# A change to a kernel

A Trainium2 kernel in Tile. Each change is traced through the code before it is run; then its result is given, and at the end why.

## The inputs

From the reference program:

~~~python
D_MODEL = 1024
BATCH = 1
SEQ = 256
DEPTH = 2
N_MIXERS = 4
RMS_EPS = 1e-6
ROPE_THETA = 500000.0
ROPE_FRACTION = 4
A_HEADS = 8
A_HEAD_DIM = D_MODEL // A_HEADS
MOBA_BLOCK = 256
MOBA_TOPK = 3
MOBA_QCHUNK = 16
B_HEADS = 8
B_HEAD_DIM = D_MODEL // (2 * B_HEADS)
B_QBLOCK = 128
SUBLN_EPS = 1e-5
C_WIDTH = D_MODEL
C_BLOCKS = 8
C_BLOCK_DIM = C_WIDTH // C_BLOCKS
C_CONV = 4
LRU_C = 8.0
D_HEADS = 4
D_QK_DIM = D_MODEL // D_HEADS
D_V_DIM = 2 * D_QK_DIM
RET_CHUNK = 128
RET_THETA = 10000.0
GN_EPS = 1e-5
D_FF = 2816
FFN_CONV = 3
kernel_name = "hybrid_moba_diffattn_rglru_retention_trunk"
~~~

The reference program's inputs, by name, type and shape:

~~~text
x: float32 [1, 256, 1024]
norm_mix_g: float32 [2, 1024]
norm_ffn_g: float32 [2, 1024]
norm_final_g: float32 [1024]
a_w_in: float32 [1, 1024, 3072]
a_w_out: float32 [1, 1024, 1024]
b_w_in: float32 [1, 1024, 3072]
b_w_out: float32 [1, 1024, 1024]
b_lam_q1: float32 [1, 64]
b_lam_k1: float32 [1, 64]
b_lam_q2: float32 [1, 64]
b_lam_k2: float32 [1, 64]
b_subln_g: float32 [1, 128]
c_w_in: float32 [0, 1024, 2048]
c_conv_w: float32 [0, 4, 1024]
c_conv_b: float32 [0, 1024]
c_w_a: float32 [0, 8, 128, 128]
c_b_a: float32 [0, 8, 128]
c_w_x: float32 [0, 8, 128, 128]
c_b_x: float32 [0, 8, 128]
c_lambda: float32 [0, 1024]
c_w_out: float32 [0, 1024, 1024]
d_w_in: float32 [0, 1024, 6144]
d_gn_g: float32 [0, 2048]
d_w_out: float32 [0, 2048, 1024]
ffn_w_in: float32 [2, 1024, 5632]
ffn_conv_w: float32 [2, 3, 2816]
ffn_conv_b: float32 [2, 2816]
ffn_w_out: float32 [2, 2816, 1024]
~~~

## The kernel

This version passes the check below.

~~~python
import math
from contextlib import ExitStack
import concourse.bass as bass
import concourse.tile as tile
from concourse import mybir
from concourse._compat import with_exitstack
from concourse.masks import make_identity
F32 = mybir.dt.float32
F32R = mybir.dt.float32r
AF = mybir.ActivationFunctionType
ALU = mybir.AluOpType
PSUM = bass.MemoryType.PSUM
D = 1024
S = 256
NT = S // 128
KT = D // 128
DEPTH = 2
D_FF = 2816
NP = D_FF // 256
RMS_EPS = 1e-6
SUBLN_EPS = 1e-5
LAM_INIT = 0.8 - 0.6 * math.exp(-0.3)
NEG = -1e30
CH = 2048
PER_LAYER = 16 + 3 * NP
ROT = (16, 8)
PRE = 10
@with_exitstack
def tile_trunk(
    ctx: ExitStack,
    tc: tile.TileContext,
    x: bass.AP,
    wts: bass.AP,
    gains: bass.AP,
    conv: bass.AP,
    lams: bass.AP,
    subln: bass.AP,
    rope: bass.AP,
    out: bass.AP,
):
    nc = tc.nc
    const = ctx.enter_context(tc.tile_pool(name="const", bufs=1))
    wpool = ctx.enter_context(tc.tile_pool(name="wpool", bufs=5))
    work = ctx.enter_context(tc.tile_pool(name="work", bufs=2))
    psum = ctx.enter_context(tc.tile_pool(name="psum", bufs=4, space=PSUM))
    ctx.enter_context(tc.manual_schedule())
    def acc():
        return psum.tile([128, 512], F32, name="acc")
    def wk():
        return psum.tile([128, 512], F32, name="wk")
    def arena(shape, dt=F32):
        t = work.tile([128, 1024], F32, name="arena", bufs=10)
        n = 1
        for s in shape:
            n *= s
        t = t[:, :n]
        if dt != F32:
            t = t.bitcast(dt)
        letters = "abcd"[:len(shape)]
        pat = f"p ({' '.join(letters)}) -> p {' '.join(letters)}"
        return t.rearrange(pat, **{c: s for c, s in zip(letters[:-1], shape[:-1])})
    h = [const.tile([128, D], F32, name=f"h{t}") for t in range(NT)]
    for i in range(2):
        nc.sync.dma_start(h[0][:, i * 512:(i + 1) * 512], x[0:128, i * 512:(i + 1) * 512])
    g_tiles = {}
    def load_gain(i):
        row = work.tile([1, D], F32, name="grow", bufs=1)
        nc.sync.dma_start(row, gains[i:i + 1, :])
        g_tiles[i] = work.tile([128, D], F32, name="gain", bufs=2)
        nc.gpsimd.partition_broadcast(g_tiles[i], row)
    cm05 = const.tile([128, 4], F32, name="cm05")
    nc.gpsimd.memset(cm05, -0.5)
    warm = const.tile([128, 4], F32, name="warm")
    nc.scalar.activation(warm, cm05, AF.Exp)
    ident = const.tile([128, 128], F32, name="ident")
    make_identity(nc, ident)
    load_gain(0)
    raws, WH, WL = {}, {}, {}
    n_chunks = DEPTH * PER_LAYER
    state = {"dma": 0, "split": 0}
    def dma_upto(n):
        while state["dma"] <= min(n, n_chunks - 1):
            c = state["dma"]
            r = wpool.tile([128, CH], F32, name="raw", bufs=3)
            if c < 2:
                for i in range(2):
                    nc.sync.dma_start(r[:, i * 1024:(i + 1) * 1024], wts[c, :, i * 1024:(i + 1) * 1024])
                    if c == 0 and i == 0:
                        nc.sync.dma_start(h[1], x[128:256, :])
            else:
                nc.sync.dma_start(r, wts[c])
            raws[c] = r
            state["dma"] += 1
    def split_upto(n):
        while state["split"] < min(n, 2 * n_chunks):
            c, i = divmod(state["split"], 2)
            if i == 0:
                dma_upto(c)
                WH[c] = wpool.tile([128, CH], F32R, name="wh")
                WL[c] = wpool.tile([128, CH], F32R, name="wl")
            s = slice(i * 1024, (i + 1) * 1024)
            r = raws[c][:, s]
            nc.scalar.copy(WH[c][:, s], r)
            nc.vector.tensor_tensor(WL[c][:, s], r, WH[c][:, s].bitcast(F32), op=ALU.subtract)
            state["split"] += 1
            if i == 1:
                raws.pop(c)
                dma_upto(c + 3)
    def pump(c):
        return [(2, lambda: split_upto(2 * c + 1)), (14, lambda: split_upto(2 * c + 2))]
    dma_upto(1)
    mask = const.tile([128, 384], F32, name="mask")
    nc.gpsimd.memset(mask, 0.0)
    for s in (0, 256):
        nc.gpsimd.affine_select(out=mask[:, s:s + 128], in_=mask[:, s:s + 128],
                                compare_op=ALU.is_ge, fill=NEG, base=0,
                                pattern=[[-1, 128]], channel_multiplier=1)
    rope_t = const.tile([128, 192], F32, name="rope")
    nc.sync.dma_start(rope_t, rope)
    conv_t = const.tile([128, DEPTH, 2 * NP, 4], F32, name="conv")
    nc.sync.dma_start(conv_t, conv)
    sub_t = const.tile([128, 1], F32, name="sub")
    nc.sync.dma_start(sub_t, subln)
    lam_t = const.tile([128, 4, 64], F32, name="lamv")
    nc.sync.dma_start(lam_t, bass.AP(tensor=lams.tensor, offset=lams.offset,
                                       ap=[[0, 128], [64, 4], [1, 64]]))
    nlam = const.tile([128, 1], F32, name="nlam")
    gs = const.tile([128, 1], F32, name="gs")
    def lam_setup():
        lp = work.tile([128, 64], F32, name="lp", bufs=1)
        ls = work.tile([128, 2], F32, name="ls", bufs=1)
        for i in range(2):
            nc.vector.tensor_tensor(lp, lam_t[:, 2 * i], lam_t[:, 2 * i + 1], op=ALU.mult)
            nc.vector.reduce_sum(ls[:, i:i + 1], lp, axis=mybir.AxisListType.X)
        le = work.tile([128, 2], F32, name="le", bufs=1)
        nc.scalar.activation(le, ls, AF.Exp)
        nc.vector.scalar_tensor_tensor(nlam, le[:, 1:2], -LAM_INIT, le[:, 0:1],
                                       op0=ALU.add, op1=ALU.subtract)
        nc.vector.tensor_scalar(gs, sub_t, 1.0 - LAM_INIT, None, op0=ALU.mult)
    xh = const.tile([128, NT, KT, 128], F32R, name="xh")
    xl = const.tile([128, NT, KT, 128], F32R, name="xl")
    st = {}
    def stats(t, i):
        if i == 0:
            st[t] = (work.tile([128, D], F32, name="hn"), work.tile([128, 4], F32, name="st"))
        hn, s = st[t]
        c = slice(i * 512, (i + 1) * 512)
        nc.scalar.activation(hn[:, c], h[t][:, c], AF.Square, scale=1.0 / 32.0,
                             accum_out=s[:, i:i + 1])
    def normalise(t, gi):
        hn, s = st[t]
        nc.vector.scalar_tensor_tensor(s[:, 2:3], s[:, 0:1], RMS_EPS, s[:, 1:2],
                                       op0=ALU.add, op1=ALU.add)
        nc.gpsimd.tensor_tensor(s[:, 3:4], s[:, 2:3], cm05[:, 0:1], op=ALU.pow)
        for i in range(2):
            c = slice(i * 512, (i + 1) * 512)
            nc.vector.scalar_tensor_tensor(hn[:, c], h[t][:, c], s[:, 3:4], g_tiles[gi][:, c],
                                           op0=ALU.mult, op1=ALU.mult)
    def norm_t(t, i):
        hn, _ = st[t]
        p = wk()
        for k in range(4):
            nc.tensor.transpose(p[:, k * 128:(k + 1) * 128],
                                hn[:, (4 * i + k) * 128:(4 * i + k + 1) * 128], ident)
        p = p.rearrange("p (k q) -> p k q", k=4)
        ks = slice(4 * i, 4 * i + 4)
        nc.scalar.copy(xh[:, t, ks], p)
        nc.vector.tensor_tensor(xl[:, t, ks], p, xh[:, t, ks].bitcast(F32), op=ALU.subtract)
    def mm(o, l, r, start, stop):
        return lambda: nc.tensor.matmul(o, l, r() if callable(r) else r, start=start, stop=stop)
    def passes(n, lh, ll, rh, rl):
        return ([(k, lh, rh) for k in range(n)] + [(k, lh, rl) for k in range(n)]
                + [(k, ll, rh) for k in range(n)])
    def run(main, smalls=()):
        n = len(main)
        at = {}
        for pos, f in smalls:
            at.setdefault(min(pos, n), []).append(f)
        for i in range(n + 1):
            for f in at.get(i, []):
                f()
            if i < n:
                main[i]()
    def proj(o, c0, t):
        r = []
        for ph in range(3):
            for k in range(KT):
                l = (xh, xh, xl)[ph][:, t, k]
                w = (WH, WL, WH)[ph][c0 + k // 4]
                r.append(mm(o, l, w[:, (k % 4) * 512:(k % 4 + 1) * 512],
                            ph == 0 and k == 0, ph == 2 and k == KT - 1))
        return r
    def proj_part(o, c, k0, t, first, last):
        r = []
        for ph in range(3):
            for k in (k0, k0 + 1):
                l = (xh, xh, xl)[ph][:, t, 4 * (c % 2) + k]
                w = (WH, WL, WH)[ph]
                r.append(mm(o, l, lambda w=w, k=k: w[c][:, k * 512:(k + 1) * 512], first and ph == 0 and k == k0,
                            last and ph == 2 and k == k0 + 1))
        return r
    def mixer(layer, base):
        hd = 128 if layer == 0 else 64
        nh = 512 // hd
        half = ROT[layer]
        scale = hd ** -0.5
        o0 = 0 if layer == 0 else 128
        cc = rope_t[:, o0:o0 + 4 * half].rearrange("p (t i e) -> p t i e", t=2, i=2)
        ss = rope_t[:, o0 + 4 * half:o0 + 8 * half].rearrange("p (t i e) -> p t i e", t=2, i=2)
        fill = {}
        tr = {}
        vs = {}
        pt = {}
        oT = {}
        rot = {}
        def evac_qk(p, kind, hf, t):
            pv = p.rearrange("p (n e) -> p n e", n=nh)
            q = work.tile([128, nh, hd], F32, name="qsb", bufs=3)
            pr = pv[:, :, :2 * half].rearrange("p n (i e) -> p n i e", i=2)
            t1 = work.tile([128, nh, 2, half], F32, name="rp1", bufs=1)
            t2 = work.tile([128, nh, 2, half], F32, name="rp2", bufs=1)
            nc.scalar.copy(q[:, :, 2 * half:], pv[:, :, 2 * half:])
            nc.vector.tensor_tensor(t1, pr, cc[:, t, None].to_broadcast([128, nh, 2, half]), op=ALU.mult)
            for i in range(2):
                nc.vector.tensor_tensor(t2[:, :, i], pr[:, :, 1 - i],
                                        ss[:, t, i, None].to_broadcast([128, nh, half]), op=ALU.mult)
            nc.vector.tensor_tensor(q[:, :, :2 * half].rearrange("p n (i e) -> p n i e", i=2),
                                    t1, t2, op=ALU.add)
            rot[kind, hf, t] = q
        def trans(kind, hf, t):
            q = rot.pop((kind, hf, t)).rearrange("p n e -> p (n e)")
            if t == 0:
                tr[kind, hf] = arena([NT, 4, 128])
            p = wk()
            for k in range(4):
                nc.tensor.transpose(p[:, k * 128:(k + 1) * 128], q[:, k * 128:(k + 1) * 128], ident)
            nc.scalar.copy(tr[kind, hf][:, t], p.rearrange("p (k q) -> p k q", k=4))
        def evac_v(p, hf, t):
            if t == 0:
                vs[hf] = arena([NT, 512])
            nc.scalar.copy(vs[hf][:, t], p)
        maps = 1 if layer == 0 else 2
        probs = {}
        def scores(hh):
            hf, hl = divmod(hh, 4)
            q, k = tr["q", hf], tr["k", hf]
            es = []
            sm = work.tile([128, 4, 2 * maps], F32, name="smx", bufs=3)
            for m in range(maps):
                r = slice(m * hd, (m + 1) * hd) if maps == 2 else slice(0, 128)
                p = wk()
                for b, (tq, tk) in enumerate(((0, 0), (1, 0), (1, 1))):
                    nc.tensor.matmul(p[:, b * 128:(b + 1) * 128], q[r, tq, hl], k[r, tk, hl],
                                     start=True, stop=True)
                s = work.tile([128, 384], F32, name="sc", bufs=4)
                for tq in range(2):
                    c = slice(0, 128) if tq == 0 else slice(128, 384)
                    i = 2 * m + tq
                    nc.vector.tensor_tensor_reduce(s[:, c], p[:, c], mask[:, c], 1.0, NEG,
                                                   op0=ALU.add, op1=ALU.max,
                                                   accum_out=sm[:, 0, i:i + 1])
                es.append(s)
            nc.vector.tensor_scalar(sm[:, 1], sm[:, 0], -scale, None, op0=ALU.mult)
            for m in range(maps):
                for tq in range(2):
                    c = slice(0, 128) if tq == 0 else slice(128, 384)
                    i = 2 * m + tq
                    nc.scalar.activation(es[m][:, c], es[m][:, c], AF.Exp, bias=sm[:, 1, i:i + 1],
                                         scale=scale, accum_out=sm[:, 2, i:i + 1])
            probs[hh] = (es, sm)
        def weigh(hh):
            es, sm = probs[hh]
            nc.vector.reciprocal(sm[:, 3], sm[:, 2])
            if maps == 2:
                nc.vector.tensor_scalar(sm[:, 3, 2:4], sm[:, 3, 2:4], nlam, None, op0=ALU.mult)
            for tq in range(2):
                c = slice(0, 128) if tq == 0 else slice(128, 384)
                if maps == 1:
                    nc.vector.tensor_scalar(es[0][:, c], es[0][:, c], sm[:, 3, tq:tq + 1], None,
                                            op0=ALU.mult)
                else:
                    nc.vector.tensor_scalar(es[1][:, c], es[1][:, c], sm[:, 3, 2 + tq:3 + tq], None,
                                            op0=ALU.mult)
                    nc.vector.scalar_tensor_tensor(es[0][:, c], es[0][:, c], sm[:, 3, tq:tq + 1],
                                                   es[1][:, c], op0=ALU.mult, op1=ALU.add)
        def trans_p(hh):
            es, _ = probs.pop(hh)
            if hh % 2 == 0:
                pt[hh // 2] = arena([2, 384])
            p = wk()
            for b in range(3):
                nc.tensor.transpose(p[:, b * 128:(b + 1) * 128], es[0][:, b * 128:(b + 1) * 128], ident)
            nc.scalar.copy(pt[hh // 2][:, hh % 2], p[:, :384])
        def oT_of(hf):
            if hf not in oT:
                oT[hf] = (arena([NT, 4, 128], F32R), arena([NT, 4, 128], F32R))
            return oT[hf]
        def av_a(pair):
            hf = pair // 2
            v = vs[hf]
            p = wk()
            for j in range(2):
                hl = (2 * pair + j) % 4
                P = pt[pair][:, j]
                vv = [v[:, t, hl * 128:(hl + 1) * 128] for t in range(2)]
                o = p[:, j * 256:(j + 1) * 256]
                nc.tensor.matmul(o[:, 0:128], vv[0], P[:, 0:128], start=True, stop=True)
                nc.tensor.matmul(o[:, 128:256], vv[0], P[:, 128:256], start=True, stop=False)
                nc.tensor.matmul(o[:, 128:256], vv[1], P[:, 256:384], start=False, stop=True)
            oh, ol = oT_of(hf)
            k = (2 * pair) % 4
            pv = p.rearrange("p (j t q) -> p t j q", j=2, t=2)
            nc.scalar.copy(oh[:, :, k:k + 2], pv)
            nc.vector.tensor_tensor(ol[:, :, k:k + 2], pv, oh[:, :, k:k + 2].bitcast(F32),
                                    op=ALU.subtract)
        on = {}
        def av_b(hf, t):
            v = vs[hf]
            p = wk()
            for hl in range(4):
                P = pt[2 * hf + hl // 2][:, hl % 2]
                vv = [v[:, i, hl * 128:(hl + 1) * 128] for i in range(2)]
                o = p[:, hl * 128:(hl + 1) * 128]
                if t == 0:
                    nc.tensor.matmul(o, P[:, 0:128], vv[0], start=True, stop=True)
                else:
                    nc.tensor.matmul(o, P[:, 128:256], vv[0], start=True, stop=False)
                    nc.tensor.matmul(o, P[:, 256:384], vv[1], start=False, stop=True)
            o = work.tile([128, 4, 128], F32, name="qsb", bufs=3)
            s = work.tile([128, 3, 4], F32, name="sub")
            nc.scalar.activation(o.rearrange("p n e -> p (n e)"), p, AF.Square, scale=128 ** -0.5)
            nc.vector.reduce_sum(s[:, 0], o, axis=mybir.AxisListType.X)
            nc.vector.tensor_scalar(s[:, 1], s[:, 0], SUBLN_EPS, None, op0=ALU.add)
            nc.gpsimd.tensor_tensor(s[:, 2], s[:, 1], cm05, op=ALU.pow)
            nc.vector.tensor_tensor(o, p.rearrange("p (n e) -> p n e", n=4),
                                    s[:, 2, :, None].to_broadcast([128, 4, 128]), op=ALU.mult)
            on[hf, t] = o
        def trans_o(hf, t):
            o = on.pop((hf, t))
            oh, ol = oT_of(hf)
            p = wk()
            for k in range(4):
                nc.tensor.transpose(p[:, k * 128:(k + 1) * 128], o[:, k], ident)
            pv = p.rearrange("p (k q) -> p k q", k=4)
            nc.scalar.activation(oh[:, t], pv, AF.Copy, scale=gs)
            nc.vector.scalar_tensor_tensor(ol[:, t], pv, gs, oh[:, t].bitcast(F32),
                                           op0=ALU.mult, op1=ALU.subtract)
        def ev(time, f, *a):
            sl = int(time)
            fill.setdefault(sl, []).append((int((time - sl) * 24), lambda: f(*a)))
        for i, kind in enumerate("qk"):
            for hf in range(2):
                for t in range(2):
                    ev(4 * hf + 2 * i + t + 1.7, trans, kind, hf, t)
        starts = ((5.05, 5.55, 6.05, 6.55, 9.05, 9.5, 10.0, 10.5) if layer == 0 else
                  (5.05, 6.0, 7.0, 8.0, 9.05, 9.7, 10.4, 11.05))
        for hh, s in enumerate(starts):
            ev(s, scores, hh)
            ev(s + 0.46, weigh, hh)
            ev(s + 0.92, trans_p, hh)
        if layer == 0:
            for i, s in enumerate((10.6, 11.0, 12.3, 12.6)):
                ev(s, av_a, i)
        else:
            for t in range(2):
                ev(10.35 + 0.3 * t, av_b, 0, t)
                ev(11.25 + 0.3 * t, trans_o, 0, t)
                ev(12.35 + 0.3 * t, av_b, 1, t)
                ev(13.25 + 0.3 * t, trans_o, 1, t)
        order = [("q", 0), ("k", 0), ("q", 1), ("k", 1), ("v", 0), ("v", 1)]
        slot = 0
        def evac(p, kind, hf, t):
            return lambda: evac_v(p, hf, t) if kind == "v" else evac_qk(p, kind, hf, t)
        if layer == 0:
            ps = [acc(), acc()]
            main = []
            for c in range(2):
                for t in range(2):
                    for k in (0, 2):
                        main += proj_part(ps[t], c, k, t, c == 0 and k == 0, c == 1 and k == 2)
            sm = [(12, lambda: norm_t(1, 0)), (12, lambda: norm_t(1, 1)),
                  (12, lambda: split_upto(4)), (18, lambda: split_upto(5)),
                  (24, lambda: split_upto(6)), (30, lambda: split_upto(7)),
                  (36, evac(ps[0], "q", 0, 0)), (37, lambda: split_upto(8)), (44, lambda: split_upto(9))]
            sm += [(p + 24, f) for p, f in fill.get(1, [])]
            run(main, sm)
            load_gain(1)
            fill.setdefault(2, []).insert(0, (0, evac(ps[1], "q", 0, 1)))
            fill[2].append((12, lam_setup))
        for i, (kind, hf) in enumerate(order):
            for t in range(2):
                if layer or slot > 1:
                    if slot == 0:
                        sm = [(17, lambda: norm_t(1, 0)), (21, lambda: norm_t(1, 1))]
                    else:
                        sm = fill.get(slot, [])
                    p = acc()
                    run(proj(p, base + 2 * i, t), pump(base + 2 * i + 3 + t) + sm)
                    if slot == 0:
                        load_gain(2 * layer + 1)
                    fill.setdefault(slot + 1, []).insert(0, (0, evac(p, kind, hf, t)))
                slot += 1
        b = base + 12
        po = {}
        def part(hf, t, n, lo):
            oh, ol = oT[lo]
            c = b + 2 * lo + n
            r = []
            for ph in range(3):
                for k in range(4):
                    r.append(mm(po[t, n], (oh, oh, ol)[ph][:, t, k],
                                (WH, WL, WH)[ph][c][:, k * 512:(k + 1) * 512],
                                lo == 0 and ph == 0 and k == 0, lo == 1 and ph == 2 and k == 3))
            return r
        for n in range(2):
            for t in range(2):
                po[t, n] = acc()
            run(part(0, 0, n, 0) + part(0, 1, n, 0), fill.get(slot, []) + pump(b + n + 4))
            slot += 1
        split_upto(2 * (b + 6) + 2)
        tail(lambda t: part(1, t, 0, 1), lambda t: part(1, t, 1, 1), po, 2 * layer + 1)
    def tail(m0, m1, po, gi):
        run(m0(0) + m1(0), [(12, lambda: add_h(0, 0, po[0, 0]))])
        add_h(0, 1, po[0, 1])
        normalise(0, gi)
        run(m0(1) + m1(1), [(12, lambda: add_h(1, 0, po[1, 0]))]
            + ([(16, lambda: norm_t(0, 0)), (20, lambda: norm_t(0, 1))] if gi < 2 * DEPTH else []))
        add_h(1, 1, po[1, 1])
        normalise(1, gi)
    def add_h(t, n, p):
        c = slice(n * 512, (n + 1) * 512)
        nc.vector.tensor_tensor(h[t][:, c], p, h[t][:, c], op=ALU.add)
        stats(t, n)
    def ffn(layer, base):
        gi = 2 * layer + 1
        def chunk(j, what):
            return base + 3 * j + (0, 1, 2)[what]
        G = {}
        def first_pair(t):
            p = acc()
            r = []
            for u in range(2):
                for ph in range(3):
                    for k in range(KT):
                        r.append(mm(p[:, u * 256:(u + 1) * 256], (xh, xh, xl)[ph][:, t, k],
                                    (WH, WL, WH)[ph][chunk_of[0, u]][:, k * 256:(k + 1) * 256],
                                    ph == 0 and k == 0, ph == 2 and k == KT - 1))
            return p, r
        def form_b(j, u):
            p = wk()
            c = chunk_of[j, u]
            r = []
            for b in range(2):
                for ph in range(3):
                    for k in range(KT):
                        w = (WH, WL, WH)[ph][c].rearrange("p (k b f) -> p k b f", k=KT, b=2)
                        r.append(mm(p[:, b * 256:(b + 1) * 256], w[:, k, b],
                                    (xh, xh, xl)[ph][:, :, k],
                                    ph == 0 and k == 0, ph == 2 and k == KT - 1))
            return p, r
        def post_gate(j, p):
            y = work.tile([128, 2, 256], F32, name="qsb", bufs=3)
            for b in range(2):
                cw = conv_t[:, layer, 2 * j + b]
                pb = p[:, b * 256:(b + 1) * 256]
                nc.scalar.activation(y[:, b], pb, AF.Identity, bias=cw[:, 3:4], scale=cw[:, 2:3])
                for s in (1, 2):
                    nc.vector.scalar_tensor_tensor(y[:, b, s:], pb[:, :256 - s], cw[:, 2 - s:3 - s],
                                                   y[:, b, s:], op0=ALU.mult, op1=ALU.add)
            nc.scalar.activation(y, y, AF.Silu)
            G[j] = y
        def post_up(j, p):
            y = G[j]
            nc.vector.tensor_tensor(y, y, p.rearrange("p (b q) -> p b q", b=2), op=ALU.mult)
            g = arena([2, 2, 256], F32R)
            nc.scalar.copy(g[:, 0], y)
            nc.vector.tensor_tensor(g[:, 1], y, g[:, 0].bitcast(F32), op=ALU.subtract)
            G[j] = g
        po = {}
        def outp(j, t, n):
            g = G[j]
            c = chunk_of[j, 2]
            r = []
            for ph in range(3):
                for k in range(2):
                    r.append(mm(po[t, n], g[:, (0, 0, 1)[ph], k, t * 128:(t + 1) * 128],
                                (WH, WL, WH)[ph][c][:, k * 1024 + n * 512:k * 1024 + (n + 1) * 512],
                                j == 0 and ph == 0 and k == 0, j == NP - 1 and ph == 2 and k == 1))
            return r
        seq = ffn_order()
        chunk_of = {key: base + i for i, key in enumerate(seq)}
        tok = {}
        tok[0], r = first_pair(0)
        run(r, [(36, lambda: norm_t(1, 0)), (41, lambda: norm_t(1, 1))])
        split_upto(2 * (base + 4) + 2)
        load_gain(gi + 1)
        pg = wk()
        pu = wk()
        def turn(t):
            for u, p in enumerate((pg, pu)):
                for b in range(2):
                    nc.tensor.transpose(p[:, b * 256 + t * 128:b * 256 + (t + 1) * 128],
                                        ts[t][:, u * 256 + b * 128:u * 256 + (b + 1) * 128], ident)
        ts = {}
        def evac_tok(t):
            ts[t] = work.tile([128, 512], F32, name="qsb", bufs=3)
            nc.scalar.copy(ts[t], tok[t])
        evac_tok(0)
        tok[1], r = first_pair(1)
        run(r, [(24, lambda: turn(0))])
        evac_tok(1)
        split_upto(2 * (base + 5) + 2)
        p, r = form_b(1, 0)
        def both():
            turn(1)
            post_gate(0, pg)
            post_up(0, pu)
        run(r, [(16, both)])
        post_gate(1, p)
        split_upto(2 * (base + 6) + 2)
        p, r = form_b(1, 1)
        run(r)
        post_up(1, p)
        for t in range(2):
            for n in range(2):
                po[t, n] = acc()
        for j in range(2, NP):
            for u in range(2):
                split_upto(2 * (chunk_of[j, u] + 3) + 2)
                p, r = form_b(j, u)
                run(r)
                (post_gate if u == 0 else post_up)(j, p)
                if u == 0:
                    split_upto(2 * (chunk_of[j, u] + 4) + 2)
                    r = []
                    for t in range(2):
                        for n in range(2):
                            r += outp(j - 2, t, n)
                    run(r)
        split_upto(2 * (base + len(seq) + 2) + 2)
        tail(lambda t: outp(NP - 2, t, 0) + outp(NP - 1, t, 0),
             lambda t: outp(NP - 2, t, 1) + outp(NP - 1, t, 1), po, gi + 1)
    def finish():
        for t in range(NT):
            for i in range(2):
                c = slice(i * 512, (i + 1) * 512)
                nc.sync.dma_start(out[t * 128:(t + 1) * 128, c], st[t][0][:, c])
    w = wk()
    for i in range(PRE):
        nc.tensor.transpose(w[:, :128], ident, ident)
    stats(0, 0)
    stats(0, 1)
    normalise(0, 0)
    split_upto(1)
    norm_t(0, 0)
    norm_t(0, 1)
    stats(1, 0)
    stats(1, 1)
    normalise(1, 0)
    split_upto(2)
    for layer in range(DEPTH):
        base = layer * PER_LAYER
        mixer(layer, base)
        ffn(layer, base + 16)
    finish()
def ffn_order():
    seq = [(0, 0), (0, 1), (1, 0), (1, 1)]
    for j in range(2, NP):
        seq += [(j, 0), (j - 2, 2), (j, 1)]
    seq += [(NP - 2, 2), (NP - 1, 2)]
    return seq
def kernel(**inputs):
    import numpy as np
    import concourse.bacc as _bacc
    import concourse.tile as _tile
    from concourse.bass_utils import run_bass_kernel_spmd as _run
    a = {n: np.ascontiguousarray(np.asarray(v)) for n, v in inputs.items()}
    f = np.float32
    chunks = []
    def rows(w):
        return w.reshape(-1, 128, w.shape[1]).transpose(1, 0, 2)
    for layer, m in enumerate("ab"):
        w = a[f"{m}_w_in"][0]
        for part, hf in ((0, 0), (1, 0), (0, 1), (1, 1), (2, 0), (2, 1)):
            c = rows(w[:, part * D + hf * 512:part * D + (hf + 1) * 512])
            chunks += [c[:, 0:4], c[:, 4:8]]
        w = a[f"{m}_w_out"][0]
        for k in range(2):
            for n in range(2):
                chunks.append(rows(w[k * 512:(k + 1) * 512, n * 512:(n + 1) * 512]))
        wi, wo = a["ffn_w_in"][layer], a["ffn_w_out"][layer]
        for j, u in ffn_order():
            s = slice(j * 256, (j + 1) * 256)
            if u == 2:
                chunks.append(rows(wo[s]))
            else:
                chunks.append(rows(wi[:, u * D_FF:(u + 1) * D_FF][:, s]))
    wts = np.stack([c.reshape(128, CH) for c in chunks])
    gains = np.stack([a["norm_mix_g"][0], a["norm_ffn_g"][0], a["norm_mix_g"][1], a["norm_ffn_g"][1],
                      a["norm_final_g"]])
    conv = np.concatenate([a["ffn_conv_w"], a["ffn_conv_b"][:, None]], axis=1)
    conv = np.ascontiguousarray(conv.reshape(DEPTH, 4, 2 * NP, 128).transpose(3, 0, 2, 1))
    lams = np.stack([a[f"b_lam_{n}"][0] for n in ("q1", "k1", "q2", "k2")])
    subln = np.ascontiguousarray(a["b_subln_g"][0][:, None])
    tables = []
    for half in ROT:
        inv = f(500000.0) ** (-np.arange(0, 2 * half, 2, dtype=f) / f(2 * half))
        ang = np.arange(S, dtype=f)[:, None] * inv.astype(f)[None, :]
        cos = np.cos(ang.astype(np.float64)).astype(f)
        sin = np.sin(ang.astype(np.float64)).astype(f)
        for pair in ((cos, cos), (-sin, sin)):
            t = np.stack(pair, axis=1).reshape(NT, 128, 2 * half).transpose(1, 0, 2)
            tables.append(t.reshape(128, -1))
    rope = np.ascontiguousarray(np.concatenate(tables, axis=1))
    arrays = {"x": a["x"][0], "wts": wts, "gains": gains, "conv": conv, "lams": lams,
              "subln": subln, "rope": rope}
    nc = _bacc.Bacc("TRN2", target_bir_lowering=False, num_devices=1)
    feed, args = {}, []
    for name, v in arrays.items():
        v = np.ascontiguousarray(v)
        feed[f"in_{name}_dram"] = v
        args.append(nc.dram_tensor(f"in_{name}_dram", v.shape, mybir.dt.from_np(v.dtype),
                                   kind="ExternalInput").ap())
    args.append(nc.dram_tensor("out_0_dram", (S, D), F32, kind="ExternalOutput").ap())
    with _tile.TileContext(nc) as tc:
        tile_trunk(tc, *args)
    r = _run(nc, [feed], core_ids=[0])
    return np.asarray(r.results[0]["out_0_dram"]).reshape(1, S, D)
~~~

## The check

Each version is built for the chip and then run in the instruction-level simulator with its race detector on. The run must end, and the outputs must be finite and agree with the reference within bounds. A version can fail by a data race, a semaphore race, a deadlock, NaN or inf, wrong values, a read of memory that it has not written, or a refusal by the build. The simulator fills memory that was never written with NaN and refuses most reads of bytes that still belong to an earlier tile. Tile gives a tile its slot at its first write; tiles of one tag take their slots in the order in which the code first writes them, while other ready work may be reordered; a deadlock over slots is found when the kernel is built. The race detector takes semaphore waits and drains, with what follows from them, as order. Queue order serves between TensorE's matmuls and transposes, except in the row-tile case below; on another engine it does not order a compute instruction's write after an earlier compute instruction's read, whatever the distance. It also counts as data races, when nothing orders them, two engines on one PSUM bank and 32-partition quadrant, reads included; two matmuls from different row tiles of one tiling mode into one bank and quadrant; and two Pool instructions in which different Q7 cores both read or both write the same 16 partitions, the cores being counted from each operand's start partition. A wait on an engine's compute instruction covers its earlier compute instructions. Most reads of SBUF or PSUM bytes last written under another tensor's name are refused, padding included.

## Change 1, to the kernel above

~~~diff
--- before.py
+++ after.py
@@ -24,7 +24,7 @@
 CH = 2048
 PER_LAYER = 16 + 3 * NP
 ROT = (16, 8)
-PRE = 10
+PRE = 22
 @with_exitstack
 def tile_trunk(
     ctx: ExitStack,
@@ -60,13 +60,14 @@
         pat = f"p ({' '.join(letters)}) -> p {' '.join(letters)}"
         return t.rearrange(pat, **{c: s for c, s in zip(letters[:-1], shape[:-1])})
     h = [const.tile([128, D], F32, name=f"h{t}") for t in range(NT)]
-    for i in range(2):
-        nc.sync.dma_start(h[0][:, i * 512:(i + 1) * 512], x[0:128, i * 512:(i + 1) * 512])
     g_tiles = {}
+    def load_x(t, i):
+        c = slice(i * 512, (i + 1) * 512)
+        nc.sync.dma_start(h[t][:, c], x[t * 128:(t + 1) * 128, c])
     def load_gain(i):
-        row = work.tile([1, D], F32, name="grow", bufs=1)
+        row = work.tile([128, D], F32, name="junk", bufs=1)[0:1]
         nc.sync.dma_start(row, gains[i:i + 1, :])
-        g_tiles[i] = work.tile([128, D], F32, name="gain", bufs=2)
+        g_tiles[i] = work.tile([128, D], F32, name="gain", bufs=1)
         nc.gpsimd.partition_broadcast(g_tiles[i], row)
     cm05 = const.tile([128, 4], F32, name="cm05")
     nc.gpsimd.memset(cm05, -0.5)
@@ -75,18 +76,23 @@
     ident = const.tile([128, 128], F32, name="ident")
     make_identity(nc, ident)
     load_gain(0)
+    load_x(0, 0)
     raws, WH, WL = {}, {}, {}
     n_chunks = DEPTH * PER_LAYER
     state = {"dma": 0, "split": 0}
     def dma_upto(n):
         while state["dma"] <= min(n, n_chunks - 1):
             c = state["dma"]
-            r = wpool.tile([128, CH], F32, name="raw", bufs=3)
-            if c < 2:
+            r = wpool.tile([128, CH], F32, name="raw", bufs=2)
+            if c == 0:
+                for i in range(4):
+                    nc.sync.dma_start(r[:, i * 512:(i + 1) * 512], wts[c, :, i * 512:(i + 1) * 512])
+                    if i == 1:
+                        load_x(1, 0)
+            elif c == 1:
                 for i in range(2):
+                    load_x(i, 1)
                     nc.sync.dma_start(r[:, i * 1024:(i + 1) * 1024], wts[c, :, i * 1024:(i + 1) * 1024])
-                    if c == 0 and i == 0:
-                        nc.sync.dma_start(h[1], x[128:256, :])
             else:
                 nc.sync.dma_start(r, wts[c])
             raws[c] = r
@@ -98,10 +104,12 @@
                 dma_upto(c)
                 WH[c] = wpool.tile([128, CH], F32R, name="wh")
                 WL[c] = wpool.tile([128, CH], F32R, name="wl")
-            s = slice(i * 1024, (i + 1) * 1024)
-            r = raws[c][:, s]
-            nc.scalar.copy(WH[c][:, s], r)
-            nc.vector.tensor_tensor(WL[c][:, s], r, WH[c][:, s].bitcast(F32), op=ALU.subtract)
+            n = 512 if c == 0 else 1024
+            for s in range(i * 1024, (i + 1) * 1024, n):
+                s = slice(s, s + n)
+                r = raws[c][:, s]
+                nc.scalar.copy(WH[c][:, s], r)
+                nc.vector.tensor_tensor(WL[c][:, s], r, WH[c][:, s].bitcast(F32), op=ALU.subtract)
             state["split"] += 1
             if i == 1:
                 raws.pop(c)
@@ -140,22 +148,27 @@
     xh = const.tile([128, NT, KT, 128], F32R, name="xh")
     xl = const.tile([128, NT, KT, 128], F32R, name="xl")
     st = {}
+    def cols(i):
+        return slice(i * 512, (i + 1) * 512)
+    def start_norm(t):
+        st[t] = (work.tile([128, D], F32, name="hn"), work.tile([128, 4], F32, name="st"))
     def stats(t, i):
-        if i == 0:
-            st[t] = (work.tile([128, D], F32, name="hn"), work.tile([128, 4], F32, name="st"))
-        hn, s = st[t]
-        c = slice(i * 512, (i + 1) * 512)
-        nc.scalar.activation(hn[:, c], h[t][:, c], AF.Square, scale=1.0 / 32.0,
-                             accum_out=s[:, i:i + 1])
-    def normalise(t, gi):
-        hn, s = st[t]
+        junk = work.tile([128, D], F32, name="junk", bufs=1)[:, cols(i)]
+        nc.scalar.activation(junk, h[t][:, cols(i)], AF.Square, scale=1.0 / 32.0,
+                             accum_out=st[t][1][:, i:i + 1])
+    def rstd(t):
+        s = st[t][1]
         nc.vector.scalar_tensor_tensor(s[:, 2:3], s[:, 0:1], RMS_EPS, s[:, 1:2],
                                        op0=ALU.add, op1=ALU.add)
         nc.gpsimd.tensor_tensor(s[:, 3:4], s[:, 2:3], cm05[:, 0:1], op=ALU.pow)
+    def times_gain(t, i, gi):
+        nc.vector.tensor_tensor(st[t][0][:, cols(i)], h[t][:, cols(i)], g_tiles[gi][:, cols(i)],
+                                op=ALU.mult)
+    def normalise(t, gi):
+        rstd(t)
         for i in range(2):
-            c = slice(i * 512, (i + 1) * 512)
-            nc.vector.scalar_tensor_tensor(hn[:, c], h[t][:, c], s[:, 3:4], g_tiles[gi][:, c],
-                                           op0=ALU.mult, op1=ALU.mult)
+            nc.vector.scalar_tensor_tensor(st[t][0][:, cols(i)], h[t][:, cols(i)], st[t][1][:, 3:4],
+                                           g_tiles[gi][:, cols(i)], op0=ALU.mult, op1=ALU.mult)
     def norm_t(t, i):
         hn, _ = st[t]
         p = wk()
@@ -205,8 +218,8 @@
         half = ROT[layer]
         scale = hd ** -0.5
         o0 = 0 if layer == 0 else 128
-        cc = rope_t[:, o0:o0 + 4 * half].rearrange("p (t i e) -> p t i e", t=2, i=2)
-        ss = rope_t[:, o0 + 4 * half:o0 + 8 * half].rearrange("p (t i e) -> p t i e", t=2, i=2)
+        cc = rope_t[:, o0:o0 + 4 * half].rearrange("p (t e) -> p t e", t=2)
+        ss = rope_t[:, o0 + 4 * half:o0 + 8 * half].rearrange("p (t e) -> p t e", t=2)
         fill = {}
         tr = {}
         vs = {}
@@ -214,18 +227,21 @@
         oT = {}
         rot = {}
         def evac_qk(p, kind, hf, t):
+            r = st[t][1][:, 3:4]
             pv = p.rearrange("p (n e) -> p n e", n=nh)
             q = work.tile([128, nh, hd], F32, name="qsb", bufs=3)
-            pr = pv[:, :, :2 * half].rearrange("p n (i e) -> p n i e", i=2)
-            t1 = work.tile([128, nh, 2, half], F32, name="rp1", bufs=1)
-            t2 = work.tile([128, nh, 2, half], F32, name="rp2", bufs=1)
-            nc.scalar.copy(q[:, :, 2 * half:], pv[:, :, 2 * half:])
-            nc.vector.tensor_tensor(t1, pr, cc[:, t, None].to_broadcast([128, nh, 2, half]), op=ALU.mult)
+            t1 = work.tile([128, nh, 2 * half], F32, name="rp1", bufs=1)
+            t2 = work.tile([128, nh, 2 * half], F32, name="rp2", bufs=1)
+            nc.vector.scalar_tensor_tensor(t1, pv[:, :, :2 * half], r,
+                                           cc[:, t, None].to_broadcast([128, nh, 2 * half]),
+                                           op0=ALU.mult, op1=ALU.mult)
             for i in range(2):
-                nc.vector.tensor_tensor(t2[:, :, i], pr[:, :, 1 - i],
-                                        ss[:, t, i, None].to_broadcast([128, nh, half]), op=ALU.mult)
-            nc.vector.tensor_tensor(q[:, :, :2 * half].rearrange("p n (i e) -> p n i e", i=2),
-                                    t1, t2, op=ALU.add)
+                a, b = slice(i * half, (i + 1) * half), slice((1 - i) * half, (2 - i) * half)
+                nc.vector.scalar_tensor_tensor(t2[:, :, a], pv[:, :, b], r,
+                                               ss[:, t, None, a].to_broadcast([128, nh, half]),
+                                               op0=ALU.mult, op1=ALU.mult)
+            nc.vector.tensor_tensor(q[:, :, :2 * half], t1, t2, op=ALU.add)
+            nc.scalar.activation(q[:, :, 2 * half:], pv[:, :, 2 * half:], AF.Copy, scale=r)
             rot[kind, hf, t] = q
         def trans(kind, hf, t):
             q = rot.pop((kind, hf, t)).rearrange("p n e -> p (n e)")
@@ -238,7 +254,7 @@
         def evac_v(p, hf, t):
             if t == 0:
                 vs[hf] = arena([NT, 512])
-            nc.scalar.copy(vs[hf][:, t], p)
+            nc.scalar.activation(vs[hf][:, t], p, AF.Copy, scale=st[t][1][:, 3:4])
         maps = 1 if layer == 0 else 2
         probs = {}
         def scores(hh):
@@ -374,15 +390,20 @@
         if layer == 0:
             ps = [acc(), acc()]
             main = []
-            for c in range(2):
-                for t in range(2):
-                    for k in (0, 2):
-                        main += proj_part(ps[t], c, k, t, c == 0 and k == 0, c == 1 and k == 2)
-            sm = [(12, lambda: norm_t(1, 0)), (12, lambda: norm_t(1, 1)),
-                  (12, lambda: split_upto(4)), (18, lambda: split_upto(5)),
-                  (24, lambda: split_upto(6)), (30, lambda: split_upto(7)),
-                  (36, evac(ps[0], "q", 0, 0)), (37, lambda: split_upto(8)), (44, lambda: split_upto(9))]
-            sm += [(p + 24, f) for p, f in fill.get(1, [])]
+            for c, k, t in ((0, 0, 0), (0, 2, 0), (0, 0, 1), (0, 2, 1),
+                            (1, 0, 0), (1, 0, 1), (1, 2, 0), (1, 2, 1)):
+                main += proj_part(ps[t], c, k, t, c == 0 and k == 0, c == 1 and k == 2)
+            sm = [(2, lambda: times_gain(1, 0, 0)), (5, lambda: split_upto(2)),
+                  (11, lambda: norm_t(1, 0)),
+                  (12, lambda: times_gain(0, 1, 0)), (14, lambda: norm_t(0, 1)),
+                  (15, lambda: times_gain(1, 1, 0)), (15, lambda: split_upto(3)),
+                  (24, lambda: norm_t(1, 1)), (25, lambda: split_upto(4))]
+            for t in range(2):
+                sm += [(26, lambda t=t: stats(t, 0)), (26, lambda t=t: stats(t, 1)),
+                       (26, lambda t=t: rstd(t))]
+            sm += [(30, lambda: split_upto(5)), (32, lambda: split_upto(6)), (40, lambda: split_upto(7)),
+                   (42, evac(ps[0], "q", 0, 0)), (43, lambda: split_upto(8)), (47, lambda: split_upto(9))]
+            fill.setdefault(2, []).extend((2, f) for p, f in fill.get(1, []))
             run(main, sm)
             load_gain(1)
             fill.setdefault(2, []).insert(0, (0, evac(ps[1], "q", 0, 1)))
@@ -391,7 +412,7 @@
             for t in range(2):
                 if layer or slot > 1:
                     if slot == 0:
-                        sm = [(17, lambda: norm_t(1, 0)), (21, lambda: norm_t(1, 1))]
+                        sm = [(8, lambda: norm_t(1, 0)), (14, lambda: norm_t(1, 1))]
                     else:
                         sm = fill.get(slot, [])
                     p = acc()
@@ -420,17 +441,27 @@
         split_upto(2 * (b + 6) + 2)
         tail(lambda t: part(1, t, 0, 1), lambda t: part(1, t, 1, 1), po, 2 * layer + 1)
     def tail(m0, m1, po, gi):
-        run(m0(0) + m1(0), [(12, lambda: add_h(0, 0, po[0, 0]))])
-        add_h(0, 1, po[0, 1])
-        normalise(0, gi)
-        run(m0(1) + m1(1), [(12, lambda: add_h(1, 0, po[1, 0]))]
-            + ([(16, lambda: norm_t(0, 0)), (20, lambda: norm_t(0, 1))] if gi < 2 * DEPTH else []))
-        add_h(1, 1, po[1, 1])
-        normalise(1, gi)
-    def add_h(t, n, p):
-        c = slice(n * 512, (n + 1) * 512)
-        nc.vector.tensor_tensor(h[t][:, c], p, h[t][:, c], op=ALU.add)
-        stats(t, n)
+        mix = gi == 2
+        last = gi == 2 * DEPTH
+        def add_h(t, n):
+            if n == 0:
+                start_norm(t)
+            c = cols(n)
+            nc.vector.tensor_tensor(h[t][:, c], po[t, n], h[t][:, c], op=ALU.add)
+            stats(t, n)
+            if mix:
+                times_gain(t, n, gi)
+            if n == 1:
+                rstd(t) if mix else normalise(t, gi)
+        run(m0(0) + m1(0), [(12, lambda: add_h(0, 0))])
+        add_h(0, 1)
+        sm = [(12, lambda: add_h(1, 0))]
+        if mix:
+            sm += [(4, lambda: norm_t(0, 0)), (10, lambda: norm_t(0, 1))]
+        elif not last:
+            sm += [(16, lambda: norm_t(0, 0)), (20, lambda: norm_t(0, 1))]
+        run(m0(1) + m1(1), sm)
+        add_h(1, 1)
     def ffn(layer, base):
         gi = 2 * layer + 1
         def chunk(j, what):
@@ -548,16 +579,11 @@
     w = wk()
     for i in range(PRE):
         nc.tensor.transpose(w[:, :128], ident, ident)
-    stats(0, 0)
-    stats(0, 1)
-    normalise(0, 0)
+    for t in range(2):
+        start_norm(t)
+    times_gain(0, 0, 0)
+    norm_t(0, 0)
     split_upto(1)
-    norm_t(0, 0)
-    norm_t(0, 1)
-    stats(1, 0)
-    stats(1, 1)
-    normalise(1, 0)
-    split_upto(2)
     for layer in range(DEPTH):
         base = layer * PER_LAYER
         mixer(layer, base)
~~~

### Trace

1. Hunks, in order.
   - PRE goes from 10 to 22: more warm-up transposes into `w`, one wk bank.
   - The x loads become `load_x(t, i)`, by halves.
   - `grow` becomes row 0 of tag `junk` (bufs=1). `gain` drops from 2 bufs to 1.
   - `raw` drops from 3 bufs to 2. Chunk 0 loads in four pieces and chunk 1 in two, with x halves between them.
   - `split_upto` splits chunk 0 in pieces of 512 and introduces a local `n`.
   - `stats` writes its squares to `junk`. `start_norm`, `rstd` and `times_gain` are new.
   - `evac_qk` and `evac_v` multiply by the per-token rstd, since mixer inputs are no longer scaled by it.
   - The layer 0 opening is reordered, and its slot 1 fill moves to slot 2. `tail` gets a mix branch. The prologue shrinks.

2. x loads. `load_x(0,0)` comes before the weights, `load_x(1,0)` after piece 1 of chunk 0, and `load_x(0,1)` and `load_x(1,1)` inside chunk 1. All four halves of `h` are therefore written before `times_gain` or `stats` reads them. Chunk 0's four pieces cover columns 0 to 2047.

3. `gain` with one buffer: does a reader of gain i come after gain i+1 is loaded? Gain 0 is last read by `times_gain(1, 1, 0)` at position 15, and `load_gain(1)` follows `run(main, sm)`. Gain 1 is last read in the mixer tail, before the ffn's `load_gain(gi + 1)`. Gain 2 is last read in `add_h(1, 1)`, before layer 1 slot 0 calls `load_gain(3)`. Each reader precedes the next load.

4. Deferred rstd: are the values right? Projections put tokens on partitions, so multiplying by `st[t][1][:, 3:4]` there equals scaling the input rows. RoPE is linear, and both its products take `r`. `rstd` for both t is issued at position 26, and the first evac comes at 42. For layer 1, `mix = gi == 2` selects `rstd(t)` without normalising. The ffn and final norms (gi 1, 3, 4) still call `normalise`. `st[t]` is replaced only in a tail, after the v evacuations of slot 12. The scalar operands are `[128,1]` SBUF fp32, and `AF.Copy` with a tensor scale already stands in `trans_o`. The values hold.

5. Layer 0 positions, six matmuls per part.
   - 0-5 need `norm_t(0,0)` and the first half of chunk 0.
   - 6-11 need its second half, asked for at 5.
   - 12-23 need xh[1] blocks 0-3, `norm_t(1,0)` at 11.
   - 24-29 need `norm_t(0,1)` at 14 and chunk 1's first half, asked for at 15.
   - 30-35 need `norm_t(1,1)` at 24.
   - 36-47 need chunk 1's second half, asked for at 25.
   
   `ps[0]` ends at 41 and is evacuated at 42. Start and stop each fall once per bank.

6. `raw` with 2 bufs: `dma_upto(c + 3)` still runs after chunk c. For c=0 it asks for raw 2 (raw 0's slot) and raw 3 (raw 1's slot). Raw 1's readers are split later in code, so the raw 3 DMA waits for work that is coded after it. On the sync queue only later raws, gains and outputs stand behind it. If ACT and DVE go on, split 1 needs only raw 1, already issued, so this alone need not close a cycle.

7. The split loop itself. The header is `def split_upto(n):` with `while state["split"] < min(n, 2 * n_chunks):`. The new body line is `n = 512 if c == 0 else 1024`. Does this overwrite the argument? Yes: the same local name is read again by the loop condition.

8. Run it by hand. PER_LAYER is 16 + 33 = 49, so `n_chunks` is 98 and `2 * n_chunks` is 196. The prologue calls `split_upto(1)`.
   - First trip: split=0, c=0, i=0, n becomes 512, split becomes 1.
   - The condition is now 1 < min(512, 196) = 196, so the loop goes on.
   - Second trip: c=0, i=1, then `dma_upto(3)`.
   - Third trip: c=1, n=1024, and the bound stays 196.
   - Middle trip, split=10: c=5, which allocates `WH[5]` and `WL[5]`.
   - Last trip: split=195, c=97.
   
   All 98 chunks are split in code before a single projection matmul. Every later `split_upto` does nothing.

9. Slots. `wh` and `wl` have 5 buffers each, from `wpool` with `bufs=5`. Chunks 0 to 4 fill them. `WH[5]` takes the slot of `WH[0]`, which is free only once all readers of `WH[0]` are done. Those are the matmuls at positions 0-23, including 12-23 for t=1.

10. What do those t=1 matmuls need? `xh[:, 1, 0:4]`, written in `norm_t(1, 0)` by `nc.scalar.copy(xh[:, t, ks], p)`, and `xl`, written on VectorE. Their input hn[1] comes from VectorE's `times_gain(1, 0, 0)`. All of these are coded after the 98 splits. On ScalarE the copy into `WH[5]` stands ahead of the `xh[1]` copy. On VectorE the subtract into `WL[5]` stands ahead of `times_gain(1, 0, 0)`. The Trainium skill gives both engines strict FIFO queues.

11. Cycle, in code order: ACT's copy into `WH[5]` waits for the release of `WH[0]`. The release waits for PE matmuls 12-23. Those wait for `xh[1]`, which waits behind the `WH[5]` copy on ACT. DVE closes the same ring. The kernel enters `tc.manual_schedule()`, which suggests that the written order is kept per engine. The body of that call is not printed. Were ready work free to overtake, the `xh[1]` copy could go first and the splits would be mere prefetch, with right values.

12. Remaining places. `junk` (bufs=1) alternates between gain rows and squares in code order, each earlier user coded before the next writer. SBUF shrinks: raw by 8 KiB, gain by 4 KiB. `finish` reads hn written by `normalise(t, 4)`. The fill moved to slot 2 runs `trans("q",0,0)` at 2, after its evac at 42 of the opening, and before `trans("q",0,1)` at 16.

13. Weighing. Arithmetic, spaces and operands hold. The overwritten `n` makes the first `split_upto(1)` emit all 196 halves through five slots, ahead of the work that would free them. With the code's order kept, that is a slot deadlock found at build. The residual doubt is whether ready work may overtake under the manual schedule, in which case the version would pass. The forecast is a deadlock.

Verdict before the run: it deadlocks (chance of passing: 20 in 100).

### Result

The version deadlocked.

~~~text
DeadlockException: Deadlock detected!
Tile wh_197 (needed by I-199, InstTensorCopy from kernel.py::111) is waiting for a slot of tag 'wh' (without tag= or offset=, a tile's tag is its name) of pool 'wpool' (bufs=5); all of that tag's slots are held by wh_151, wh_165, wh_173, wh_181, wh_189.
Tile raw_195 (needed by I-196, InstDMACopy from kernel.py::97) is waiting for a slot of tag 'raw' (without tag= or offset=, a tile's tag is its name) of pool 'wpool' (bufs=2); all of that tag's slots are held by raw_179, raw_187.
If the tiles on a line above must be live at the same time, raise bufs= for their tag or give some of them another tag.
  line 651, in kernel: with _tile.TileContext(nc) as tc:
~~~

## Trying a fix

Steps 7 to 11 found it: `n = 512 if c == 0 else 1024` raises the loop's bound. `wh_197` is `WH[5]`, refused with `wh_151` to `wh_189`, chunks 0 to 4, holding all five slots; `raw_195`, chunk 7, waits behind chunks 5 and 6. The piece width needs its own name.

~~~diff
--- before.py
+++ after.py
@@ -105,7 +105,7 @@
                 WH[c] = wpool.tile([128, CH], F32R, name="wh")
                 WL[c] = wpool.tile([128, CH], F32R, name="wl")
-            n = 512 if c == 0 else 1024
-            for s in range(i * 1024, (i + 1) * 1024, n):
-                s = slice(s, s + n)
+            width = 512 if c == 0 else 1024
+            for s in range(i * 1024, (i + 1) * 1024, width):
+                s = slice(s, s + width)
                 r = raws[c][:, s]
                 nc.scalar.copy(WH[c][:, s], r)
~~~

With `width`, `split_upto(1)` stops after one half, and the opening ends at nine halves, within five `wh` slots. The remaining risk is `raw` with two buffers: `load_gain(1)` stands on the sync queue behind raw 6, which waits for chunk 4's last split in slot 2. That split does not need gain 1, and the later gain loads follow the same pattern, so no cycle appears. A value fault or race hidden by the deadlock remains possible but unlikely. Chance of passing: 88 in 100.

The patched version passed the check.

The run confirms that the rebound `n` was the fault and that no second one stood behind it for these inputs. The patch cures it, adds no order and gives up no part of the change: chunk 0 keeps its pieces of 512. Two `raw` buffers and one `gain` buffer passed, but only together with the other hunks, and not on a chip. Computing the bound once before the `while` would mend it too.

## Why change 1 failed

A Python parameter rebound inside a loop changes every later test that reads it, so the line added for a piece width also set how far ahead the splits run. The rule comes from the code. Before the change, `split_upto` used only `c`, `i`, `s` and `r` as locals, so the caller's bound held and each split into a reused slot was coded after the matmuls that free it.

On a chip. The build stops while the instructions are being ordered, so no program exists and nothing reaches a chip.

The trace in hindsight. The forecast was right. Steps 7 and 8 decided it, and steps 9 to 11 carried it to the sixth `wh` tile. Step 9 is inexact: a third of matmuls 0-23 read `WL[0]` instead of `WH[0]`, and the VectorE subtracts read `WH[0]` too. The ring stands, since some of matmuls 12-23 do read `WH[0]`.

Step 11 rested on the unprinted body of `tc.manual_schedule()`. The result settles that doubt, since the work that would have freed a slot did not overtake the splits. Step 6's doubt about two `raw` slots is settled by the patched version, which keeps them and passed.

To carry over. When an edit adds a local variable inside a loop, check whether its name already holds a value, a parameter or another local, that the loop condition or later code reads again, then run the first call by hand and compare the tiles it allocates with `bufs`.
